# Start-up rework: moves Pool's share of the first weight splits and input squares to ScalarE and VectorE, splits the first loads more finely, and computes the input RMS scale with Ln/Exp

A Trainium2 kernel in raw Bass, reviewed for correctness before it was run.

## The reference

~~~python
import math
import jax, jax.numpy as jnp
from jax import lax
import numpy as np
D_MODEL = 2048
BATCH = 1
SEQ = 512
DEPTH = 1
DEC_BATCH = 8
DEC_SEQ = 1
PAST_LEN = 1024
PAGE_SIZE = 128
MIX_WIDTH = D_MODEL
HEAD_DIM = 128
SB_HEADS = (MIX_WIDTH // 2) // HEAD_DIM
CM_DIM = 128
CM_HEADS = (MIX_WIDTH - SB_HEADS * HEAD_DIM) // CM_DIM
SB_W = SB_HEADS * HEAD_DIM
CM_W = CM_HEADS * CM_DIM
IN_W = 3 * SB_W + 2 * CM_W
CHUNK = 128
Q_BLOCK = 128
D_FF = ((8 * D_MODEL // 3 + 255) // 256) * 256
PLE_DIM = 256
EPS = 1e-6
SB_SCALE = 1.0 / math.sqrt(HEAD_DIM)
SB_BIAS_MIN = 2.0
SB_BIAS_MAX = 8.0
kernel_name = "hymba_stickbreak_chunkmlp_decode_step"
def rmsnorm(x, g):
    xf = x.astype(jnp.float32)
    y = xf * lax.rsqrt(jnp.mean(xf * xf, axis=-1, keepdims=True) + EPS)
    return (y * g.astype(jnp.float32)).astype(x.dtype)
def layernorm(x, g, b):
    xf = x.astype(jnp.float32)
    mu = jnp.mean(xf, axis=-1, keepdims=True)
    xc = xf - mu
    y = xc * lax.rsqrt(jnp.mean(xc * xc, axis=-1, keepdims=True) + EPS)
    return (y * g.astype(jnp.float32) + b.astype(jnp.float32)).astype(x.dtype)
def mixer_inputs(h, g_mix, w_in, g_q, g_k, sgu_ln_g, sgu_ln_b):
    B, L, _ = h.shape
    z = rmsnorm(h, g_mix) @ w_in
    q, k, v, u, vc = jnp.split(z, [SB_W, 2 * SB_W, 3 * SB_W, 3 * SB_W + CM_W], axis=-1)
    q = rmsnorm(q.reshape(B, L, SB_HEADS, HEAD_DIM), g_q)
    k = rmsnorm(k.reshape(B, L, SB_HEADS, HEAD_DIM), g_k)
    v = v.reshape(B, L, SB_HEADS, HEAD_DIM)
    u = jax.nn.gelu(u, approximate=False).reshape(B, L, CM_HEADS, CM_DIM)
    vc = jax.nn.gelu(vc, approximate=False).reshape(B, L, CM_HEADS, CM_DIM)
    vc = layernorm(vc, sgu_ln_g, sgu_ln_b)
    return q, k, v, u, vc
def stick_breaking(q, k, v, sb_bias, q_pos, k_pos):
    z = jnp.einsum('bqhd,bkhd->bhqk', q.astype(jnp.float32), k.astype(jnp.float32)) * SB_SCALE
    z = z + sb_bias.astype(jnp.float32)[None, :, None, None]
    causal = k_pos[None, :] < q_pos[:, None]
    log_keep = jnp.where(causal, jax.nn.log_sigmoid(-z), 0.0)
    after = lax.cumsum(log_keep, axis=3, reverse=True) - log_keep
    a = jnp.where(causal, jnp.exp(jax.nn.log_sigmoid(z) + after), 0.0)
    return jnp.einsum('bhqk,bkhd->bqhd', a, v.astype(jnp.float32)).astype(v.dtype)
def stick_breaking_prompt(q, k, v, sb_bias):
    B, L, H, D = q.shape
    nb = L // Q_BLOCK
    qb = q.reshape(B, nb, Q_BLOCK, H, D).transpose(1, 0, 2, 3, 4)
    pos = jnp.arange(L, dtype=jnp.int32)
    qpos_b = pos.reshape(nb, Q_BLOCK)
    out = lax.map(lambda args: stick_breaking(args[0], k, v, sb_bias, args[1], pos), (qb, qpos_b))
    return out.transpose(1, 0, 2, 3, 4).reshape(B, L, H, D)
def chunk_mlp(u, vn, w_s, b_s):
    B, L, H, D = vn.shape
    pad = (-L) % CHUNK
    vp = jnp.pad(vn, ((0, 0), (0, pad), (0, 0), (0, 0)))
    nc = (L + pad) // CHUNK
    vch = vp.reshape(B, nc, CHUNK, H, D)
    mask = jnp.tril(jnp.ones((CHUNK, CHUNK), dtype=bool))
    wm = jnp.where(mask[None], w_s, 0.0)
    mixed = jnp.einsum('hts,bcshd->bcthd', wm, vch) + b_s.T[:, :, None]
    mixed = mixed.reshape(B, nc * CHUNK, H, D)[:, :L]
    return (u * mixed).astype(u.dtype)
def layer_out(h, o_sb, o_cm, p, g_out_sb, g_out_cm, w_out, g_ffn, w_gate, w_up, w_down,
              g_ple, w_ple_gate, w_ple_proj):
    B, L, _ = h.shape
    o = jnp.concatenate([rmsnorm(o_sb.reshape(B, L, SB_W), g_out_sb),
                         rmsnorm(o_cm.reshape(B, L, CM_W), g_out_cm)], axis=-1)
    h = h + o @ w_out
    f = rmsnorm(h, g_ffn)
    h = h + (jax.nn.silu(f @ w_gate) * (f @ w_up)) @ w_down
    h = h + jax.nn.sigmoid(rmsnorm(h, g_ple) @ w_ple_gate) * (p @ w_ple_proj)
    return h
def setup_inputs(seed: int = 0) -> dict:
    key = jax.random.key(seed)
    ks = jax.random.split(key, 32)
    n_pages = PAST_LEN // PAGE_SIZE
    n_used = DEC_BATCH * n_pages
    n_phys = n_used + max(1, n_used // 4)
    def nrm(k, shape, s):
        return jax.random.normal(k, shape, jnp.float32) * s
    def gain(k, shape):
        return 1.0 + 0.1 * jax.random.normal(k, shape, jnp.float32)
    page_table = jax.random.permutation(ks[4], n_phys)[:n_used].reshape(DEC_BATCH, n_pages).astype(jnp.int32)
    sb_bias = (-jnp.linspace(SB_BIAS_MIN, SB_BIAS_MAX, SB_HEADS, dtype=jnp.float32)[None, :]
               + nrm(ks[25], (DEPTH, SB_HEADS), 0.1))
    return {
        "x_prompt": nrm(ks[0], (BATCH, SEQ, D_MODEL), 1.0),
        "x_sample": nrm(ks[1], (DEC_BATCH, DEC_SEQ, D_MODEL), 1.0),
        "cache_k": nrm(ks[2], (DEPTH, n_phys, PAGE_SIZE, SB_HEADS, HEAD_DIM), 1.0),
        "cache_v": nrm(ks[3], (DEPTH, n_phys, PAGE_SIZE, SB_HEADS, HEAD_DIM), 1.0),
        "page_table": page_table,
        "p_prompt": nrm(ks[5], (DEPTH, BATCH, SEQ, PLE_DIM), 1.0),
        "p_sample": nrm(ks[6], (DEPTH, DEC_BATCH, DEC_SEQ, PLE_DIM), 1.0),
        "g_mix": gain(ks[7], (DEPTH, D_MODEL)),
        "w_in": nrm(ks[8], (DEPTH, D_MODEL, IN_W), D_MODEL ** -0.5),
        "g_q": gain(ks[9], (DEPTH, HEAD_DIM)),
        "g_k": gain(ks[10], (DEPTH, HEAD_DIM)),
        "sb_bias": sb_bias,
        "sgu_ln_g": gain(ks[11], (DEPTH, CM_HEADS, CM_DIM)),
        "sgu_ln_b": nrm(ks[12], (DEPTH, CM_HEADS, CM_DIM), 0.02),
        "w_s": nrm(ks[13], (DEPTH, CM_HEADS, CHUNK, CHUNK), CHUNK ** -0.5),
        "b_s": gain(ks[14], (DEPTH, CM_HEADS, CHUNK)),
        "g_out_sb": gain(ks[15], (DEPTH, SB_W)),
        "g_out_cm": gain(ks[16], (DEPTH, CM_W)),
        "w_out": nrm(ks[17], (DEPTH, MIX_WIDTH, D_MODEL), MIX_WIDTH ** -0.5),
        "g_ffn": gain(ks[18], (DEPTH, D_MODEL)),
        "w_gate": nrm(ks[19], (DEPTH, D_MODEL, D_FF), D_MODEL ** -0.5),
        "w_up": nrm(ks[20], (DEPTH, D_MODEL, D_FF), D_MODEL ** -0.5),
        "w_down": nrm(ks[21], (DEPTH, D_FF, D_MODEL), D_FF ** -0.5),
        "g_ple": gain(ks[22], (DEPTH, D_MODEL)),
        "w_ple_gate": nrm(ks[23], (DEPTH, D_MODEL, D_MODEL), D_MODEL ** -0.5),
        "w_ple_proj": nrm(ks[24], (DEPTH, PLE_DIM, D_MODEL), PLE_DIM ** -0.5),
    }
def reference(x_prompt, x_sample, cache_k, cache_v, page_table, p_prompt, p_sample,
              g_mix, w_in, g_q, g_k, sb_bias, sgu_ln_g, sgu_ln_b, w_s, b_s, g_out_sb, g_out_cm,
              w_out, g_ffn, w_gate, w_up, w_down, g_ple, w_ple_gate, w_ple_proj):
    dec_b, dec_len = x_sample.shape[0], x_sample.shape[1]
    past_len = page_table.shape[1] * cache_k.shape[2]
    q_pos_s = past_len + jnp.arange(dec_len, dtype=jnp.int32)
    k_pos_s = jnp.arange(past_len + dec_len, dtype=jnp.int32)
    hp, hs = x_prompt, x_sample
    kp_l, vp_l, ks_l, vs_l, cs_l = [], [], [], [], []
    for i in range(DEPTH):
        qp, kp, vp, up, cp = mixer_inputs(hp, g_mix[i], w_in[i], g_q[i], g_k[i], sgu_ln_g[i], sgu_ln_b[i])
        o_sb_p = stick_breaking_prompt(qp, kp, vp, sb_bias[i])
        o_cm_p = chunk_mlp(up, cp, w_s[i], b_s[i])
        hp = layer_out(hp, o_sb_p, o_cm_p, p_prompt[i], g_out_sb[i], g_out_cm[i], w_out[i],
                       g_ffn[i], w_gate[i], w_up[i], w_down[i], g_ple[i], w_ple_gate[i], w_ple_proj[i])
        qs, kn, vn, us, cs = mixer_inputs(hs, g_mix[i], w_in[i], g_q[i], g_k[i], sgu_ln_g[i], sgu_ln_b[i])
        k_past = cache_k[i][page_table].reshape(dec_b, past_len, SB_HEADS, HEAD_DIM)
        v_past = cache_v[i][page_table].reshape(dec_b, past_len, SB_HEADS, HEAD_DIM)
        k_all = jnp.concatenate([k_past.astype(kn.dtype), kn], axis=1)
        v_all = jnp.concatenate([v_past.astype(vn.dtype), vn], axis=1)
        o_sb_s = stick_breaking(qs, k_all, v_all, sb_bias[i], q_pos_s, k_pos_s)
        o_cm_s = chunk_mlp(us, cs, w_s[i], b_s[i])
        hs = layer_out(hs, o_sb_s, o_cm_s, p_sample[i], g_out_sb[i], g_out_cm[i], w_out[i],
                       g_ffn[i], w_gate[i], w_up[i], w_down[i], g_ple[i], w_ple_gate[i], w_ple_proj[i])
        kp_l.append(kp)
        vp_l.append(vp)
        ks_l.append(kn)
        vs_l.append(vn)
        cs_l.append(cs)
    k_prompt_new = jnp.stack(kp_l)
    v_prompt_new = jnp.stack(vp_l)
    k_sample_new = jnp.stack(ks_l)
    v_sample_new = jnp.stack(vs_l)
    chunk_v_sample = jnp.stack(cs_l)
    return (hp, hs, k_prompt_new, v_prompt_new, k_sample_new, v_sample_new, chunk_v_sample)
_drawn_inputs = setup_inputs
def setup_inputs(seed=0):
    import zlib
    import numpy as np
    out = dict(_drawn_inputs(seed))
    spreads = {}
    factors = {'sgu_ln_b': 2.908, 'g_ple': 4.359}
    for name, (base, spread) in spreads.items():
        noise = np.random.default_rng([zlib.crc32(name.encode()), seed]).standard_normal(out[name].shape)
        drawn = base * np.exp(spread * noise) if base else spread * noise
        out[name] = __import__('jax').numpy.asarray(drawn.astype(out[name].dtype))
    for name, factor in factors.items():
        out[name] = (out[name] * factor).astype(out[name].dtype)
    return out
~~~

## The kernel before

This version passed the check below.

Parts that the change does not touch are left out, as marked.

~~~python
from collections import namedtuple
from contextlib import ExitStack
import concourse.bass as bass
from concourse import mybir
F32 = mybir.dt.float32
F32R = mybir.dt.float32r
I32 = mybir.dt.int32
ALU = mybir.AluOpType
ACT = mybir.ActivationFunctionType
AXIS = mybir.AxisListType
P = 128
D_MODEL = 2048
PROMPT = 512
SAMPLES = 8
TOK = PROMPT + SAMPLES
HALF = TOK // 2
HEADS = 8
PAGES = 8
N_PHYS = 80
D_FF = 5632
EPS = 1e-6
SCALE = float(P) ** -0.5
KT = D_MODEL // P
SLOTS = 16
FFN_GROUP = 4
FFN_CHUNKS = D_FF // P // FFN_GROUP
U_MLP = HEADS
U_KV = U_MLP + 2 * HEADS
U_OUT = U_KV + 2 * HEADS
U_OUT_SB = U_OUT + 8
U_FFN = U_OUT_SB + 8
U_LOOP = U_FFN + 2 * FFN_GROUP
CHUNK_UNITS = 3 * FFN_GROUP
U_LAST_DOWN = U_LOOP + CHUNK_UNITS * (FFN_CHUNKS - 1)
U_PROJ = U_LAST_DOWN + FFN_GROUP
U_GATE = U_PROJ + 2
T_OUT = U_OUT
T_OUT_SB = T_OUT + KT
T_FFN = T_OUT_SB + KT
GROUPS = KT // 2
PAIR = 7
CHUNK_JOBS = 4 * PAIR + 2 * FFN_GROUP
CHUNK_ENDS = 4 * PAIR + KT
CHUNK_LOADS = 3 * FFN_GROUP
RAW_SLOTS = 3
JOB0 = 2 * U_FFN
STAGES = 4
Pair = namedtuple("Pair", "job end pair load")
Down = namedtuple("Down", "job end load")
PROJ_JOBS = 4
FIRST = [Pair(PROJ_JOBS + PAIR * i, KT + PAIR * i, i, 2 + 2 * i) for i in range(4)]
# ... lines 52 to 62 left out
LOOP = chunk(PROJ_JOBS + 4 * PAIR, KT + 4 * PAIR, 4, 2 + 8)
NEXT = chunk(LOOP[0].job + CHUNK_JOBS, LOOP[0].end + CHUNK_ENDS, 8, LOOP[0].load + CHUNK_LOADS)[0]
LAST_IT = FFN_CHUNKS - 2
LAST_DOWN = Down(NEXT.job + CHUNK_JOBS * LAST_IT, NEXT.end + CHUNK_ENDS * LAST_IT,
                 NEXT.load + CHUNK_LOADS * LAST_IT)
GATE_JOB = LAST_DOWN.job + 2 * FFN_GROUP
GATE_END = LAST_DOWN.end + KT
GATE_LOAD = LAST_DOWN.load + FFN_GROUP
def tiles_before(u):
    if u <= U_OUT:
        return u
    if u <= U_FFN:
        return T_OUT + 2 * (u - U_OUT)
    return T_FFN + u - U_FFN
X_PIECES = [0, 2, 4, 8, 12, 16]
POOL_SQUARES = 6
X_SQUARES = KT - POOL_SQUARES
POOL_LO = 2
K_PER = (3, 2)
CONSTS = 11
RING = 2
CM_ROOT = U_OUT - 2
SB_ROOT = U_OUT + 5
SB_SPLITS = {U_OUT_SB - 3 + i: range(3 * i, min(3 * i + 3, HEADS)) for i in range(3)}
K_PERIOD = 10
K_WIDE = K_PER[0] * (U_KV - K_PERIOD)
N_PAGES = SAMPLES * PAGES
def k_period(j):
    return K_PERIOD + j // K_PER[0] if j < K_WIDE else U_KV + (j - K_WIDE) // K_PER[1]
LAST_K = [k_period(PAGES * b + PAGES - 1) for b in range(SAMPLES)]
SUM_END = [p + 1 + (p + 1) % 2 for p in LAST_K]
V_FIRST = [16, 19, 22, 25, 28, 31, 34, 38]
V_SLOTS = 3
# ... lines 96 to 100 left out
V_UNITS = [u for u in range(V_FIRST[0], V_FIRST[-1] + 3) if v_pages(u)]
DIAG = lambda kb: slice(kb * P, (kb + 1) * P)
OFF = {0: 512, 1: 1024, 2: 896}
CELLS = 1280
def k_pages(period):
    return [j for j in range(N_PAGES) if k_period(j) == period]
K_SLOT = [j % 3 if j < K_WIDE else j % 2 for j in range(N_PAGES)]
# ... lines 108 to 113 left out
def build(nc, w_units, x_t, p_t, cache_k, cache_v, page_table, g_mix, g_out, g_ffn, g_ple, g_q, g_k,
          ln_g, ln_b, w_s_t, b_s, sb_bias, w_s00, y_t, k_t, v_t, chunk_v_t):
    h_dram = nc.dram_tensor("h_dram", (P, KT, TOK), F32, kind="Internal").ap()
    proj_dram = nc.dram_tensor("proj_dram", (P, KT, TOK), F32, kind="Internal").ap()
    q_rows_dram = nc.dram_tensor("q_rows_dram", (SAMPLES, HEADS * P), F32, kind="Internal").ap()
    with ExitStack() as ctx:
        def sb(name, shape, dt=F32, where=ctx):
            return where.enter_context(nc.sbuf_tensor(name, shape, dt))
        def sem(name):
            return ctx.enter_context(nc.semaphore(name))
# ... lines 124 to 153 left out
        H_KEYS, H_PAGES = 6, 12
# ... lines 155 to 216 left out
        out_ps = ctx.enter_context(nc.psum_tensor("out_ps", [P, 4, 512], F32))
        pair_ps = ctx.enter_context(nc.psum_tensor("pair_ps", [P, 2, 512], F32))
        tok_ps = ctx.enter_context(nc.psum_tensor("tok_ps", [P, 512], F32))
        mix_ps = ctx.enter_context(nc.psum_tensor("mix_ps", [P, 512], F32))
# ... lines 221 to 236 left out
        def quad(half_k, half_t, g):
            first = GROUPS * half_k + 4 * g
            return f[:, first:first + 4, half_t * HALF:(half_t + 1) * HALF]
        def halves(x):
            return x.rearrange("p (a n) -> p a n", a=2)
        gate_acc = (pair_ps[:, 0, 0:HALF], pair_ps[:, 1, 0:HALF], tok_ps[:, 0:HALF])
        up_acc = (mix_ps[:, 0:HALF], out_ps[:, 1, 0:HALF], out_ps[:, 0, 0:HALF])
        pair = pair_ps[:, :, 0:HALF]
        def last_ps(t):
            return tile_ps(t) if t else pair
        pair_flat = pair_ps[:, :, :].rearrange("p a n -> p (a n)")
        x_in = [sem(f"x_in{i}") for i in range(len(X_PIECES) - 1)]
        w_in = [sem(f"w_in{i}") for i in range(RAW_SLOTS)]
        w_in_first = sem("w_in_first")
        gain_in = sem("gain_in")
        consts_in = sem("consts_in")
        table_in = sem("table_in")
        k_in = [sem(f"k_in{i}") for i in range(3)]
        v_in = [sem(f"v_in{i}") for i in range(V_SLOTS)]
        q_rows_out = sem("q_rows_out")
        q_rows_in = sem("q_rows_in")
# ... lines 258 to 314 left out
        up_read = sem("up_read")
        up_done = sem("up_done")
        taken = sem("taken")
        act_lo_done = sem("act_lo_done")
        h_final = sem("h_final")
        built = sem("built")
        pool_lo_done = sem("pool_lo_done")
        pool_sum_done = sem("pool_sum_done")
        pool_step = sem("pool_step")
        v_used = sem("v_used")
        v_read = sem("v_read")
        h_sum_done = sem("h_sum_done")
        cm_sum_done = sem("cm_sum_done")
        sb_sum_done = sem("sb_sum_done")
# ... lines 329 to 349 left out
        def reads_before(kind, u):
            return tok_jobs.index((kind, u))
        block = ctx.enter_context(nc.Block())
        @block.sync
        def _(sp):
            def load_unit(u):
                if u in (2, 3):
                    sp.wait_ge(lo_done, u - 1)
                    sp.wait_ge(pool_lo_done, u - 1)
                elif u > 3:
                    sp.wait_ge(lo_done, 2 * u - 2 - POOL_LO)
                src = w_units[u] if u < U_FFN else w_units[U_PROJ + u - U_FFN]
                sp.dma_start(w_raw[:, u % 2, :], src).then_inc(w_in[u % 2], 16)
            def load_x(i):
                tiles = slice(X_PIECES[i], X_PIECES[i + 1])
                sp.dma_start(h[:, tiles, :], x_t[:, tiles, :]).then_inc(x_in[i], 16)
            def load_q_rows(b):
                if b:
# ... lines 368 to 377 left out
                    sp.wait_ge(k_used, k_before(j) + 1)
                sp.dma_start(k_slot(j),
                             cache_k[bass.ds(page, 1), :, :].rearrange("a p n -> (a p) n"))\
                    .then_inc(k_in[K_SLOT[j]], 16)
            load_x(0)
            half = SLOTS * P // 2
            sp.dma_start(w_raw[:, 0, 0:half], w_units[0, :, 0:half]).then_inc(w_in_first, 16)
            load_x(1)
            sp.dma_start(w_raw[:, 0, half:], w_units[0, :, half:]).then_inc(w_in[0], 16)
            for i in range(2, len(X_PIECES) - 1):
                load_x(i)
            load_unit(1)
            sp.dma_start(table[:, :], page_table).then_inc(table_in, 16)
            for dst, src in ((gain_out[:, :], g_out), (gain_ffn[:, :], g_ffn),
                             (gain_ple[:, :], g_ple), (gain_q[:, :], g_q), (gain_k[:, :], g_k),
                             (lng[:, :], ln_g), (lnb[:, :], ln_b), (w_mix[:, :, :], w_s_t),
# ... lines 394 to 400 left out
            for u in range(U_FFN):
# ... lines 402 to 432 left out
                if u == U_OUT_SB + 4:
                    sp.wait_ge(p_lo_done, 2)
                    sp.dma_start(raw(2), w_units[U_FFN]).then_inc(w_in[2], 16)
                if u > U_OUT_SB:
                    for k in range(2 * (u - U_OUT_SB - 1), 2 * (u - U_OUT_SB)):
                        sp.wait_ge(h_final, k + 1)
                        sp.dma_start(h_dram[:, k, :], h[:, k, :]).then_inc(h_kept[k % STAGES], 16)
            def keep_h(k):
                sp.wait_ge(h_final, k + 1)
                sp.dma_start(h_dram[:, k, :], h[:, k, :]).then_inc(h_kept[k % STAGES], 16)
            def after_low(job, it=0):
                sp.wait_ge(lo_done, it * CHUNK_JOBS + (JOB0 + job + 1 - POOL_LO))
            def after_sums(pair, it=0):
                sp.wait_ge(w_summed, it * 16 + 4 * (pair + 1))
            def load(i, unit, it=0):
                if isinstance(it, int):
                    src = w_units[unit + it * CHUNK_UNITS]
                else:
# ... lines 451 to 524 left out
        def _(pool):
            steps = [0]
            def chained(ins):
                steps[0] += 1
                ins.then_inc(pool_step, 1)
                pool.wait_ge(pool_step, steps[0])
            chained(pool.memset(ones[:, :], 1.0))
            chained(pool.memset(eps[:, :], EPS))
            chained(pool.memset(cm_r[:, :], 0.0))
            chained(pool.memset(sb_r[:, :], 0.0))
            chained(pool.affine_select(out=later[:, :], in_=ones[:, :], compare_op=ALU.is_gt, fill=0.0,
                                       base=0, pattern=[[-1, P]], channel_multiplier=1))
            chained(pool.affine_select(out=causal[:, :], in_=ones[:, :], compare_op=ALU.is_gt, fill=0.0,
                                       base=0, pattern=[[1, P]], channel_multiplier=-1))
            chained(pool.affine_select(out=ident[:, :], in_=ones[:, :], compare_op=ALU.is_equal,
                                       fill=0.0, base=0, pattern=[[-1, P]], channel_multiplier=1))
            pool.memset(one[:, :], 1.0).then_inc(built, 1)
            def low_w(u, j):
                pool.wait_ge(hi_done, 2 * u + j + 1)
                cols = slice(j * 8 * P, (j + 1) * 8 * P)
                pool.tensor_tensor(w_lo[:, u, cols], w_raw[:, u, cols], w_hi[:, u, cols], ALU.subtract)\
                    .then_inc(pool_lo_done, 1)
            def square_input(k):
                ins = pool.tensor_tensor(x_sq[:, k, :], h[:, k, :], h[:, k, :], ALU.mult)
                chained(ins)
                if k:
                    ins = pool.tensor_tensor(x_sq[:, 0, :], x_sq[:, 0, :], x_sq[:, k, :], ALU.add)
                    if k == POOL_SQUARES - 1:
                        ins.then_inc(pool_sum_done, 1)
                    else:
                        chained(ins)
            pool.wait_ge(x_in[0], 16)
            square_input(0)
            low_w(0, 1)
            pool.wait_ge(x_in[1], 16)
            square_input(1)
            square_input(2)
            square_input(3)
            pool.wait_ge(x_in[2], 16)
            square_input(4)
            low_w(1, 1)
            square_input(5)
            pool.wait_ge(consts_in, CONSTS * 16)
            pool.affine_select(out=w_mix[:, :, :], in_=w_mix[:, :, :], compare_op=ALU.is_ge, fill=0.0,
                               base=0, pattern=[[0, HEADS], [1, P]], channel_multiplier=-1)\
                .then_inc(built, 1)
            def load_v(j):
                page = pool.value_load(table[0:1, j:j + 1], min_val=0, max_val=N_PHYS - 1)
# ... lines 573 to 576 left out
                pool.dma_start(v_slot(j),
                               cache_v[bass.ds(page, 1), :, :].rearrange("a p n -> (a p) n"))\
                    .then_inc(v_in[j % V_SLOTS], 16)
            def add_squares(x, total, cols, done=pool_step):
                chained(pool.tensor_tensor(pool_sq[:, cols], x, x, ALU.mult))
                ins = pool.tensor_tensor(total[:, cols], total[:, cols], pool_sq[:, cols], ALU.add)
                if done is pool_step:
                    chained(ins)
                else:
                    ins.then_inc(done, 1)
                    pool.wait_ge(done, 1)
            jobs = [(v_unit(j - V_SLOTS) + 0.8, "load", j) for j in range(V_SLOTS, N_PAGES)]
# ... lines 589 to 591 left out
            pool.wait_ge(x_lo_done, KT)
            pool.wait_ge(sq_done, X_SQUARES)
            for j in range(V_SLOTS):
                load_v(j)
            for _, kind, i in sorted(jobs):
# ... lines 597 to 601 left out
                else:
                    pool.wait_ge(tok_read, reads_before("av", U_KV + 3 + 2 * i) + 1)
                    add_squares(q[:, i, 0:PROMPT], sb_r, slice(0, PROMPT))
            pool.wait_ge(v_read, len(V_UNITS))
            for i in range(HEADS):
                add_squares(q[:, i, PROMPT:TOK], sb_r, slice(PROMPT, TOK),
                            sb_sum_done if i == HEADS - 1 else pool_step)
            def sum_squares(n, k, square):
                pool.wait_ge(sq_done, X_SQUARES + 3 * HEADS + n * KT + k + 1)
                if k:
                    ins = pool.tensor_tensor(h_sum[:, :], h_sum[:, :], square, ALU.add)
                else:
                    ins = pool.tensor_copy(h_sum[:, :], square)
                ins.then_inc(h_sum_done, 1)
                pool.wait_ge(h_sum_done, n * KT + k + 1)
            for k in range(KT):
# ... lines 618 to 625 left out
                    pool.dma_start(h_dram[:, m:m + 2, :], staging[:, slot:slot + 2, :], accum_op=ALU.add)\
                        .then_inc(h_added[slot // 2], 16)
            for k in range(KT):
                sum_squares(1, k, h_sq[:, k % 2, :])
        @block.scalar
        def _(act):
            act.dma_start(gain_mix[:, :], g_mix).then_inc(gain_in, 16)
            steps = [0]
            def chained(ins):
                steps[0] += 1
                ins.then_inc(act_step, 1)
                act.wait_ge(act_step, steps[0])
            def high_w(u, j):
                cols = slice(j * 8 * P, (j + 1) * 8 * P)
                act.activation(w_hi[:, u % 2, cols], w_raw[:, u % 2, cols], ACT.Copy).then_inc(hi_done, 1)
            def split_w(u):
                act.wait_ge(w_in[u % 2], 16 * (u // 2 + 1))
# ... lines 643 to 646 left out
            def split(dst, src, gain):
                act.activation(dst, src, ACT.Copy, scale=gain).then_inc(x_hi_done, 1)
            def root(n, features, dst):
                act.wait_ge(x_sum_ready, n + 1)
                act.activation(halves(dst), pair, ACT.Sqrt, bias=eps[:, 0:1], scale=1.0 / features)\
                    .then_inc(root_done, 1)
            def load_ln_exp():
                act.preload_act_table_set("natural_log_exp_and_others")
            def rstd(n):
# ... lines 656 to 658 left out
                act.wait_ge(ln_done, n + 1)
                act.activation(sq[:, :], sq[:, :], ACT.Exp, scale=-0.5).then_inc(rstd_done, 1)
            def square_head(n, src):
                if n:
                    act.wait_ge(norm_done, n)
                act.activation(sq[:, :], src, ACT.Square).then_inc(sq_done, 1)
            def logits(i):
                act.wait_ge(z_ready, i + 1)
# ... lines 667 to 670 left out
                act.activation(z[:, 1024:CELLS], mix_ps[:, 0:CELLS - 1024], ACT.Identity,
                               bias=bias[:, i:i + 1], scale=SCALE).then_inc(z_done, 1)
            def take_turned(u):
                act.wait_ge(turned, turns.index(u) + 1)
                act.activation(v_tok[:, :, :].rearrange("p c n -> p (c n)"), tok_ps[:, :], ACT.Copy)\
                    .then_inc(tok_read, 1)
            def take_attention(i):
                act.wait_ge(av_ready, i + 1)
                act.activation(q[:, i, 0:PROMPT], tok_ps[:, :], ACT.Copy).then_inc(tok_read, 1)
            def soften(jobs):
                for l, zz, _ in jobs:
# ... lines 682 to 684 left out
                for l, _, done in jobs:
                    act.activation(l, l, ACT.Ln, bias=one[:, 0:1]).then_inc(done, 1)
            def weights_of_sample(u):
                if u - 1 in SUM_END:
                    b = SUM_END.index(u - 1)
                    act.wait_ge(arg_s_done, b + 1)
                    if b >= 3:
                        act.wait_ge(v_used, PAGES * (b - 2))
                    act.activation(a_s[:, b % 3, :], z_s[:, :], ACT.Exp).then_inc(a_s_done, 1)
            def sample_job(u):
                if u not in SUM_END:
# ... lines 696 to 698 left out
            def square_residual(k):
                act.wait_ge(h_final, k + 1)
                act.activation(f[:, k, :], h[:, k, :], ACT.Square).then_inc(sq_done, 1)
            def weigh_residual(k):
                act.wait_ge(h_sum_done, k + 1)
                act.activation(f[:, k, :], h[:, k, :], ACT.Copy, scale=gain_ffn[:, k:k + 1]).then_inc(f_done, 1)
            act.wait_ge(built, 1)
            act.activation(y[:, 0, 0:1], one[:, 0:1], ACT.Copy)
            act.wait_ge(gain_in, 16)
            for k in range(KT):
                if k in X_PIECES:
                    act.wait_ge(x_in[X_PIECES.index(k)], 16)
                split(x_hi[:, k, :], h[:, k, :], gain_mix[:, k:k + 1])
                if k == 1:
                    act.wait_ge(w_in_first, 16)
                    high_w(0, 0)
                if k == 3:
                    act.wait_ge(w_in[0], 16)
                    high_w(0, 1)
            split_w(1)
            for k in range(POOL_SQUARES, KT):
                act.activation(x_sq[:, k, :], h[:, k, :], ACT.Square).then_inc(sq_done, 1)
            split_w(2)
            chained(act.activation(y[:, 0, 1:2], one[:, 0:1], ACT.Sqrt))
            act.wait_ge(built, 2)
            root(0, D_MODEL, x_r[:, :])
            load_ln_exp()
            for u in range(1, U_FFN):
                t = u - 1
                if u <= U_MLP:
                    if u == 2:
                        split_w(u + 1)
                    act.wait_ge(out_read, t + 1)
# ... lines 732 to 760 left out
                elif u < U_OUT and u % 2 == 1:
# ... lines 762 to 765 left out
                    if i:
                        act.wait_ge(arg_done, i)
                        act.activation(z[:, :], z[:, :], ACT.Exp).then_inc(a_done, 1)
                        weights_of_sample(u)
                    rstd(2 * HEADS + i)
# ... lines 771 to 789 left out
                elif u == U_OUT + 2:
                    split_w(u + 1)
                    act.wait_ge(arg_done, HEADS)
                    act.activation(z[:, :], z[:, :], ACT.Exp).then_inc(a_done, 1)
                else:
                    split_w(u + 1)
# ... lines 796 to 802 left out
                if u == U_OUT_SB + 2:
                    act.wait_ge(p_in, 16)
                    act.wait_ge(v_out, 16 * HEADS)
                    for k in range(2):
                        act.activation(p_hi[:, k, :], p_raw[:, k, :], ACT.Copy).then_inc(p_hi_done, 1)
                if u == CM_ROOT:
                    root(1, HEADS * P, cm_r[:, :])
# ... lines 810 to 816 left out
            def take_proj(n):
                act.wait_ge(ended, n + 1)
                if n >= STAGES:
                    act.wait_ge(proj_out[n % STAGES], 16 * (n // STAGES))
                act.activation(halves(proj_stage[:, n % STAGES, :]), tile_ps(n), ACT.Copy).then_inc(proj_taken, 1)
            def high_op(i, g, src, built_at):
                act.wait_ge(op_built, built_at + g + 1)
                act.activation(ops[i][0][:, 4 * g:4 * g + 4, :], src, ACT.Copy).then_inc(op_hi_done, 1)
            def after_end(end, it=0):
                act.wait_ge(ended, it * CHUNK_ENDS + end)
            def high(job, src):
                act.activation(half_slot(w_hi, job), src, ACT.Copy).then_inc(hi_done, 1)
            def high_raw(job, i, half, it=0):
                act.wait_ge(*landed(i, it))
                high(job, raw(i)[:, half * GROUPS * P:(half + 1) * GROUPS * P])
# ... lines 832 to 851 left out
            def copy_part(n, acc):
                act.activation(part[:, n, :], acc, ACT.Copy).then_inc(copied, 1)
            def pair_of_tiles(item, after, acc, it=0, begun=False):
                x_acc, y_acc, z_acc = acc
# ... lines 856 to 879 left out
                if up:
# ... lines 881 to 883 left out
                    n = item.pair % 4 // 2
                    act.activation(act_hi[:, 2 * n:2 * n + 2, :], yg[:, :, :], ACT.Copy).then_inc(act_hi_done, 1)
                else:
                    if item.pair:
# ... lines 888 to 984 left out
            for j in range(2 * FFN_GROUP):
                for k in range(2 * j, 2 * j + 2):
# ... lines 987 to 994 left out
                    if k >= 2:
                        act.wait_ge(h_sum_done, KT + k - 1)
                    act.activation(h_sq[:, k % 2, :], h[:, k, :], ACT.Square).then_inc(sq_done, 1)
            load_ln_exp()
            act.wait_ge(x_sum_ready, 5)
            chained(act.activation(halves(h_r[:, :]), pair, ACT.Ln, bias=eps[:, 0:1], scale=1.0 / D_MODEL))
            act.activation(h_r[:, :], h_r[:, :], ACT.Exp, scale=-0.5).then_inc(root_done, 1)
            for m in range(KT):
                if m + 2 < KT:
# ... lines 1004 to 1009 left out
        def _(dve):
            count = {}
            def chained(ins, done=vec_step):
                count[done.name] = count.get(done.name, 0) + 1
                ins.then_inc(done, 1)
                dve.wait_ge(done, count[done.name])
            def low_w(u, j):
                dve.wait_ge(hi_done, 2 * u + j + 1)
                cols = slice(j * 8 * P, (j + 1) * 8 * P)
                dve.tensor_tensor(w_lo[:, u % 2, cols], w_raw[:, u % 2, cols], w_hi[:, u % 2, cols],
                                  ALU.subtract).then_inc(lo_done, 1)
            n_split = [0]
            def low_x(slot, src, gain):
                n_split[0] += 1
                dve.wait_ge(x_hi_done, n_split[0])
                dve.scalar_tensor_tensor(out=x_lo[:, slot, :], in0=src, scalar=gain, in1=x_hi[:, slot, :],
                                         op0=ALU.mult, op1=ALU.subtract).then_inc(x_lo_done, 1)
            def invert(n, dst):
                dve.wait_ge(root_done, n + 1)
                chained(dve.reciprocal(dst, dst), r_done)
            def normalise(n, dst, src, gain, done=norm_done):
# ... lines 1031 to 1066 left out
            def take_values(u):
# ... lines 1068 to 1074 left out
                else:
                    dve.wait_ge(v_read, V_UNITS.index(u))
                    dve.tensor_tensor(sums, sums, o_s_ps(u), ALU.add).then_inc(v_read, 1)
            def weigh_sample(b):
                dve.wait_ge(later_s_ready, b + 1)
# ... lines 1080 to 1109 left out
                take(T_OUT + n, sq[:, :], r[:, :])
                chained(dve.tensor_tensor(h[:, m, :], h[:, m, :], sq[:, :], ALU.add),
                        h_final if n >= KT else vec_step)
            dve.wait_ge(gain_in, 16)
            for k in range(KT):
                low_x(k, h[:, k, :], gain_mix[:, k:k + 1])
                if k == 1:
                    low_w(0, 0)
            low_w(1, 0)
            first = POOL_SQUARES
            for k in range(first + 2, KT, 2):
                dve.wait_ge(sq_done, k + 2 - first)
                chained(dve.tensor_tensor(x_sq[:, first:first + 2, :], x_sq[:, first:first + 2, :],
                                          x_sq[:, k:k + 2, :], ALU.add))
            chained(dve.tensor_tensor(x_r[:, :], x_sq[:, first, :], x_sq[:, first + 1, :], ALU.add))
            dve.wait_ge(pool_sum_done, 1)
            chained(dve.tensor_tensor(x_r[:, :], x_r[:, :], x_sq[:, 0, :], ALU.add), sum_done)
            low_w(2, 0)
            low_w(2, 1)
            dve.wait_ge(built, 2)
            invert(0, x_r[:, :])
            for u in range(1, U_FFN):
                t = u - 1
                pages = list(k_pages(u))
                def score_next(early=False):
                    if pages and not (early and pages[0] % PAGES in (0, PAGES - 1)):
                        score_page(pages.pop(0))
# ... lines 1137 to 1236 left out
            out_tile(2 * KT - 1, sb_r)
            def low(job, src, it=0):
                dve.wait_ge(hi_done, it * CHUNK_JOBS + (JOB0 + job + 1))
                dve.tensor_tensor(half_slot(w_lo, job), src, half_slot(w_hi, job), ALU.subtract)\
                    .then_inc(lo_done, 1)
            def after_low(job, it=0):
                dve.wait_ge(lo_done, it * CHUNK_JOBS + (JOB0 + job + 1 - POOL_LO))
            def low_raw(job, i, half, it=0):
                low(job, raw(i)[:, half * GROUPS * P:(half + 1) * GROUPS * P], it)
            def half_of(i, half):
                return raw(i)[:, half * GROUPS * P:(half + 1) * GROUPS * P]
            def add_weights(dst, x, w):
                dve.tensor_tensor(dst, x, w, ALU.add).then_inc(w_summed, 1)
            def prepare(item, stage, it=0):
                if isinstance(item, Down):
# ... lines 1252 to 1271 left out
            def join(dst, x, w):
                dve.tensor_tensor(dst, x, w, ALU.add).then_inc(joined, 1)
            def pair_of_tiles(item, after, acc, it=0, begun=False):
                x_acc, y_acc, z_acc = acc
# ... lines 1276 to 1295 left out
                if up:
                    dve.wait_ge(ended, it * CHUNK_ENDS + (item.end + 7))
                    dve.scalar_tensor_tensor(out=yg[:, 1, 0:HALF], in0=x_acc, scalar=-1.0, in1=yg[:, 1, 0:HALF],
                                             op0=ALU.mult, op1=ALU.mult).then_inc(up_read, 1)
                    dve.scalar_tensor_tensor(out=yg[:, 1, HALF:TOK], in0=part[:, 2, :], scalar=-1.0,
                                             in1=yg[:, 1, HALF:TOK], op0=ALU.mult, op1=ALU.mult)\
                        .then_inc(up_done, 1)
                prepare(after, 4, it)
                if up:
                    n = item.pair % 4 // 2
                    dve.wait_ge(act_hi_done, it * 2 + (item.pair // 2 + 1))
                    dve.tensor_tensor(act_lo[:, 2 * n:2 * n + 2, :], yg[:, :, :], act_hi[:, 2 * n:2 * n + 2, :],
                                      ALU.subtract).then_inc(act_lo_done, 1)
            def down_weights(item, after, it):
                for j in range(2 * FFN_GROUP):
# ... lines 1311 to 1316 left out
            def scale_op(half_k, half_t, g):
                x = quad(half_k, half_t, g)
                r = h_r[:, half_t * HALF:(half_t + 1) * HALF].unsqueeze(1).to_broadcast([P, 4, HALF])
                dve.tensor_tensor(x, x, r, ALU.mult).then_inc(op_built, 1)
            def combine_op(dst, x, scale, other, after):
                dve.wait_ge(op_built, after)
                dve.scalar_tensor_tensor(out=dst, in0=x, scalar=scale, in1=other, op0=ALU.mult, op1=ALU.subtract)\
# ... lines 1324 to 1331 left out
            add_weights(w_sum[:, :], half_of(first.load + 1, 0), half_of(first.load + 1, 1))
            dve.wait_ge(root_done, 4)
            dve.wait_ge(f_done, KT - 1)
            for g in range(2):
# ... lines 1336 to 1394 left out
            for j in range(2 * FFN_GROUP):
                for k in range(2 * j, 2 * j + 2):
                    if k % 4 == 0:
                        dve.wait_ge(h_back[k // 4], 16)
                    dve.wait_ge(ended, LAST_DOWN.end + k + 1)
                    dve.tensor_tensor(halves(h[:, k, :]), halves(h[:, k, :]), last_ps(k), ALU.add).then_inc(taken, 1)
                    if k:
                        low_x(k - 1, h[:, k - 1, :], gain_ple[:, k - 1:k])
# ... lines 1403 to 1406 left out
            low_x(KT - 1, h[:, KT - 1, :], gain_ple[:, KT - 1:KT])
            dve.wait_ge(root_done, 5)
            for m in range(KT):
                if m % HEADS == 0:
                    dve.wait_ge(proj_in_done[m // HEADS], 16)
                dve.wait_ge(ended, GATE_END + m + 1)
                dve.tensor_tensor(halves(y_gate[:, :]), tile_ps(m), halves(h_r[:, :]), ALU.mult).then_inc(taken, 1)
                if m + 2 < KT:
                    low_gate(2 * m + 4)
# ... lines 1416 to 1420 left out
        def _(pe):
# ... lines 1422 to 1428 left out
                                       start=first and n == 0, stop=last and n == len(terms) - 1)
                if last:
                    mm.then_inc(out_done, 1)
            def unit(u, tiles, operand, each=None, between={}):
                per = SLOTS // tiles
                for b in range(SLOTS):
                    if b % 8 == 0 and u >= 2:
                        pe.wait_ge(lo_done, 2 * u + b // 8 + 1 - POOL_LO)
                    elif b % 8 == 0:
                        pe.wait_ge(pool_lo_done if b else lo_done, u + 1)
                    if b in between:
                        between[b]()
                    t = tiles_before(u) + b // per
                    if b % per == 0 and t >= 2:
                        pe.wait_ge(out_read, t - 1)
                    if each:
# ... lines 1445 to 1449 left out
            def wait_free(free, reader):
                if free[0]:
                    pe.wait_ge(*free[0])
                free[0] = reader
            def sum_features(x, ready, done, reader):
                pe.wait_ge(ready, done)
                wait_free(pair_free, reader)
# ... lines 1457 to 1460 left out
            def sum_head(n):
                sum_features(sq, sq_done, X_SQUARES + n + 1, (ln_done, n + 1)).then_inc(ms_ready, 1)
            def turn(src, u, ready, done):
                pe.wait_ge(ready, done)
# ... lines 1465 to 1468 left out
            def mix(i):
                pe.wait_ge(built, 2)
                pe.wait_ge(tok_read, reads_before("turn", U_MLP + 2 + 2 * i) + 1)
                wait_free(mix_free, (mix_read, i + 1))
# ... lines 1473 to 1540 left out
            def in_operand(b):
                return x_hi[:, b, :], x_lo[:, b, :]
            unit(0, 1, in_operand, each=lambda b: pe.wait_ge(x_lo_done, b + 1))
            pe.wait_ge(built, 1)
            for u in range(1, U_FFN):
                between = {}
                if u == 1:
                    between[12] = lambda: sum_features(x_r, sum_done, 1, (root_done, 1))\
                        .then_inc(x_sum_ready, 1)
                elif u <= U_MLP:
                    between[8] = lambda n=u - 1 if u > 2 else 0: sum_head(n)
                elif u < U_KV and u % 2 == 1:
                    i = (u - U_MLP - 1) // 2
                    between[6] = lambda i=i: sum_features(vg, gelu_done, 2 * i + 1, (centred, i + 1))\
# ... lines 1555 to 1563 left out
                elif u <= U_OUT:
                    between[8] = lambda u=u: turn(y[:, 1, :], u, out_read, u)
                    if u == CM_ROOT:
                        between[10] = lambda: sum_features(cm_r, cm_sum_done, 1, (root_done, 2))\
                            .then_inc(x_sum_ready, 1)
                elif u == U_OUT + 2:
                    between[10] = lambda: attend(HEADS - 1, U_OUT + 1)
                elif u == SB_ROOT:
                    between[2] = lambda: sum_features(sb_r, sb_sum_done, 1, (root_done, 3))\
                        .then_inc(x_sum_ready, 1)
                for at, j in zip((14, 11, 7), reversed(v_pages(u))):
                    between[at] = lambda j=j, u=u: weigh_values(j, u)
# ... lines 1576 to 1579 left out
                else:
                    slot0 = HEADS if u < U_OUT_SB else 0
                    n0 = KT if u < U_OUT_SB else KT + HEADS
                    unit(u, 2, lambda b: in_operand(slot0 + b % 8), between=between,
                         each=(lambda b: pe.wait_ge(x_lo_done, n0 + b % 8 + 1))
                         if u in (U_OUT, U_OUT_SB) else None)
                if u == 2:
# ... lines 1587 to 1597 left out
                    mix((u - U_MLP - 2) // 2)
                elif U_KV < u < U_OUT and u % 2 == 1:
                    scores((u - U_KV - 1) // 2)
                elif u == U_OUT + 1:
                    sum_later(HEADS - 1)
            def after_low(job, it=0):
                pe.wait_ge(lo_done, it * CHUNK_JOBS + (JOB0 + job + 1 - POOL_LO))
            def plain_block(job, b, tile, hi, lo, first, last):
                cols = slice(b * P, (b + 1) * P)
                w_h, w_l = half_slot(w_hi, job)[:, cols], half_slot(w_lo, job)[:, cols]
                for n, (w, x) in enumerate(((w_h, hi), (w_h, lo), (w_l, hi))):
                    for a in range(2):
                        mm = pe.matmul(tile[:, a, :], w, x[:, a * HALF:(a + 1) * HALF],
# ... lines 1611 to 1652 left out
            for n in range(KT):
# ... lines 1654 to 1662 left out
                if n == 2:
                    sum_features(h_sum, h_sum_done, KT, (root_done, 4)).then_inc(x_sum_ready, 1)
            pe.wait_ge(root_done, 4)
            pe.wait_ge(tok_read, len(tok_jobs))
            pair_of_tiles(FIRST[0], gate_acc)
            pe.wait_ge(proj_taken, KT)
# ... lines 1669 to 1671 left out
            for it in range(FFN_CHUNKS - 1):
# ... lines 1673 to 1675 left out
                pe.wait_ge(joined, it * 12 + 3 * (g0.pair))
                down_tiles(down, lambda t: pe.wait_ge(staged, it * KT + (t - 1)) if t >= 2 else None, it)
                pair_of_tiles(u0, up_acc, it, staged_before=it * KT + KT)
                pair_of_tiles(g1, gate_acc, it)
# ... lines 1680 to 1703 left out
            for m in range(KT):
                pe.wait_ge(taken, KT + m - 1)
                for b in range(SLOTS):
# ... lines 1707 to 1713 left out
                    if m == 0 and b == 12:
                        sum_features(h_sum, h_sum_done, 2 * KT, (root_done, 5)).then_inc(x_sum_ready, 1)
def kernel(x_prompt, x_sample, cache_k, cache_v, page_table, p_prompt, p_sample, g_mix, w_in, g_q, g_k,
           sb_bias, sgu_ln_g, sgu_ln_b, w_s, b_s, g_out_sb, g_out_cm, w_out, g_ffn, w_gate, w_up, w_down,
# ... lines 1718 to 1770 left out
    aps = {k: nc.dram_tensor(k, v.shape, mybir.dt.from_np(v.dtype), kind="ExternalInput").ap()
           for k, v in arrays.items()}
    aps |= {k: nc.dram_tensor(k, s, F32, kind="ExternalOutput").ap() for k, s in outs.items()}
# ... lines 1774 to 1785 left out
~~~

## The change

The change shortens the path to the first matmul and takes Pool's elementwise work out of the start. The first two weight blocks arrive through ScalarE's DMA queue and are split on their own, so TensorE can begin after 256 columns instead of 1024. ScalarE now squares all sixteen input tiles, and VectorE adds them and makes every low weight part, so `POOL_LO` disappears from the counts. The input's reciprocal RMS is `exp(-0.5 ln(mean + eps))`, which keeps one activation table resident and removes the VectorE reciprocal.

~~~diff
--- before.py
+++ after.py
@@ -73,12 +73,11 @@
         return u
     if u <= U_FFN:
         return T_OUT + 2 * (u - U_OUT)
     return T_FFN + u - U_FFN
-X_PIECES = [0, 2, 4, 8, 12, 16]
-POOL_SQUARES = 6
-X_SQUARES = KT - POOL_SQUARES
-POOL_LO = 2
+X_PIECES = [0, 2, 4, 6, 8, 12, 16]
+X_SQUARES = KT
+FIRST_COLS = 2 * P
 K_PER = (3, 2)
 CONSTS = 11
 RING = 2
 CM_ROOT = U_OUT - 2
@@ -247,8 +246,9 @@
         pair_flat = pair_ps[:, :, :].rearrange("p a n -> p (a n)")
         x_in = [sem(f"x_in{i}") for i in range(len(X_PIECES) - 1)]
         w_in = [sem(f"w_in{i}") for i in range(RAW_SLOTS)]
         w_in_first = sem("w_in_first")
+        w_in_half = sem("w_in_half")
         gain_in = sem("gain_in")
         consts_in = sem("consts_in")
         table_in = sem("table_in")
         k_in = [sem(f"k_in{i}") for i in range(3)]
@@ -317,10 +317,12 @@
         taken = sem("taken")
         act_lo_done = sem("act_lo_done")
         h_final = sem("h_final")
         built = sem("built")
-        pool_lo_done = sem("pool_lo_done")
-        pool_sum_done = sem("pool_sum_done")
+        x_r_ready = sem("x_r_ready")
+        first_hi_done = sem("first_hi_done")
+        first_lo_done = sem("first_lo_done")
+        ones_built = sem("ones_built")
         pool_step = sem("pool_step")
         v_used = sem("v_used")
         v_read = sem("v_read")
         h_sum_done = sem("h_sum_done")
@@ -352,13 +354,10 @@
         block = ctx.enter_context(nc.Block())
         @block.sync
         def _(sp):
             def load_unit(u):
-                if u in (2, 3):
-                    sp.wait_ge(lo_done, u - 1)
-                    sp.wait_ge(pool_lo_done, u - 1)
-                elif u > 3:
-                    sp.wait_ge(lo_done, 2 * u - 2 - POOL_LO)
+                if u >= 2:
+                    sp.wait_ge(lo_done, 2 * u - 2)
                 src = w_units[u] if u < U_FFN else w_units[U_PROJ + u - U_FFN]
                 sp.dma_start(w_raw[:, u % 2, :], src).then_inc(w_in[u % 2], 16)
             def load_x(i):
                 tiles = slice(X_PIECES[i], X_PIECES[i + 1])
@@ -380,12 +379,13 @@
                              cache_k[bass.ds(page, 1), :, :].rearrange("a p n -> (a p) n"))\
                     .then_inc(k_in[K_SLOT[j]], 16)
             load_x(0)
             half = SLOTS * P // 2
-            sp.dma_start(w_raw[:, 0, 0:half], w_units[0, :, 0:half]).then_inc(w_in_first, 16)
+            sp.dma_start(w_raw[:, 0, FIRST_COLS:half], w_units[0, :, FIRST_COLS:half]).then_inc(w_in_half, 16)
             load_x(1)
+            load_x(2)
             sp.dma_start(w_raw[:, 0, half:], w_units[0, :, half:]).then_inc(w_in[0], 16)
-            for i in range(2, len(X_PIECES) - 1):
+            for i in range(3, len(X_PIECES) - 1):
                 load_x(i)
             load_unit(1)
             sp.dma_start(table[:, :], page_table).then_inc(table_in, 16)
             for dst, src in ((gain_out[:, :], g_out), (gain_ffn[:, :], g_ffn),
@@ -440,9 +440,9 @@
             def keep_h(k):
                 sp.wait_ge(h_final, k + 1)
                 sp.dma_start(h_dram[:, k, :], h[:, k, :]).then_inc(h_kept[k % STAGES], 16)
             def after_low(job, it=0):
-                sp.wait_ge(lo_done, it * CHUNK_JOBS + (JOB0 + job + 1 - POOL_LO))
+                sp.wait_ge(lo_done, it * CHUNK_JOBS + (JOB0 + job + 1))
             def after_sums(pair, it=0):
                 sp.wait_ge(w_summed, it * 16 + 4 * (pair + 1))
             def load(i, unit, it=0):
                 if isinstance(it, int):
@@ -527,9 +527,10 @@
             def chained(ins):
                 steps[0] += 1
                 ins.then_inc(pool_step, 1)
                 pool.wait_ge(pool_step, steps[0])
-            chained(pool.memset(ones[:, :], 1.0))
+            pool.memset(ones[:, :], 1.0).then_inc(ones_built, 1)
+            pool.wait_ge(ones_built, 1)
             chained(pool.memset(eps[:, :], EPS))
             chained(pool.memset(cm_r[:, :], 0.0))
             chained(pool.memset(sb_r[:, :], 0.0))
             chained(pool.affine_select(out=later[:, :], in_=ones[:, :], compare_op=ALU.is_gt, fill=0.0,
@@ -538,33 +539,8 @@
                                        base=0, pattern=[[1, P]], channel_multiplier=-1))
             chained(pool.affine_select(out=ident[:, :], in_=ones[:, :], compare_op=ALU.is_equal,
                                        fill=0.0, base=0, pattern=[[-1, P]], channel_multiplier=1))
             pool.memset(one[:, :], 1.0).then_inc(built, 1)
-            def low_w(u, j):
-                pool.wait_ge(hi_done, 2 * u + j + 1)
-                cols = slice(j * 8 * P, (j + 1) * 8 * P)
-                pool.tensor_tensor(w_lo[:, u, cols], w_raw[:, u, cols], w_hi[:, u, cols], ALU.subtract)\
-                    .then_inc(pool_lo_done, 1)
-            def square_input(k):
-                ins = pool.tensor_tensor(x_sq[:, k, :], h[:, k, :], h[:, k, :], ALU.mult)
-                chained(ins)
-                if k:
-                    ins = pool.tensor_tensor(x_sq[:, 0, :], x_sq[:, 0, :], x_sq[:, k, :], ALU.add)
-                    if k == POOL_SQUARES - 1:
-                        ins.then_inc(pool_sum_done, 1)
-                    else:
-                        chained(ins)
-            pool.wait_ge(x_in[0], 16)
-            square_input(0)
-            low_w(0, 1)
-            pool.wait_ge(x_in[1], 16)
-            square_input(1)
-            square_input(2)
-            square_input(3)
-            pool.wait_ge(x_in[2], 16)
-            square_input(4)
-            low_w(1, 1)
-            square_input(5)
             pool.wait_ge(consts_in, CONSTS * 16)
             pool.affine_select(out=w_mix[:, :, :], in_=w_mix[:, :, :], compare_op=ALU.is_ge, fill=0.0,
                                base=0, pattern=[[0, HEADS], [1, P]], channel_multiplier=-1)\
                 .then_inc(built, 1)
@@ -628,8 +604,9 @@
             for k in range(KT):
                 sum_squares(1, k, h_sq[:, k % 2, :])
         @block.scalar
         def _(act):
+            act.dma_start(w_raw[:, 0, 0:FIRST_COLS], w_units[0, :, 0:FIRST_COLS]).then_inc(w_in_first, 16)
             act.dma_start(gain_mix[:, :], g_mix).then_inc(gain_in, 16)
             steps = [0]
             def chained(ins):
                 steps[0] += 1
@@ -701,29 +678,35 @@
                 act.activation(f[:, k, :], h[:, k, :], ACT.Square).then_inc(sq_done, 1)
             def weigh_residual(k):
                 act.wait_ge(h_sum_done, k + 1)
                 act.activation(f[:, k, :], h[:, k, :], ACT.Copy, scale=gain_ffn[:, k:k + 1]).then_inc(f_done, 1)
-            act.wait_ge(built, 1)
-            act.activation(y[:, 0, 0:1], one[:, 0:1], ACT.Copy)
+            load_ln_exp()
             act.wait_ge(gain_in, 16)
             for k in range(KT):
                 if k in X_PIECES:
                     act.wait_ge(x_in[X_PIECES.index(k)], 16)
                 split(x_hi[:, k, :], h[:, k, :], gain_mix[:, k:k + 1])
+                if k == 0:
+                    act.wait_ge(w_in_first, 16)
+                    act.activation(w_hi[:, 0, 0:FIRST_COLS], w_raw[:, 0, 0:FIRST_COLS], ACT.Copy)\
+                        .then_inc(first_hi_done, 1)
                 if k == 1:
-                    act.wait_ge(w_in_first, 16)
-                    high_w(0, 0)
-                if k == 3:
+                    act.wait_ge(w_in_half, 16)
+                    act.activation(w_hi[:, 0, FIRST_COLS:8 * P], w_raw[:, 0, FIRST_COLS:8 * P], ACT.Copy)\
+                        .then_inc(hi_done, 1)
+                if k == 5:
                     act.wait_ge(w_in[0], 16)
                     high_w(0, 1)
             split_w(1)
-            for k in range(POOL_SQUARES, KT):
+            for k in range(KT):
                 act.activation(x_sq[:, k, :], h[:, k, :], ACT.Square).then_inc(sq_done, 1)
             split_w(2)
-            chained(act.activation(y[:, 0, 1:2], one[:, 0:1], ACT.Sqrt))
             act.wait_ge(built, 2)
-            root(0, D_MODEL, x_r[:, :])
-            load_ln_exp()
+            act.wait_ge(x_sum_ready, 1)
+            act.activation(halves(x_r[:, :]), pair, ACT.Ln, bias=eps[:, 0:1], scale=1.0 / D_MODEL)\
+                .then_inc(root_done, 1)
+            act.wait_ge(root_done, 1)
+            act.activation(x_r[:, :], x_r[:, :], ACT.Exp, scale=-0.5).then_inc(x_r_ready, 1)
             for u in range(1, U_FFN):
                 t = u - 1
                 if u <= U_MLP:
                     if u == 2:
@@ -1112,23 +1095,27 @@
                         h_final if n >= KT else vec_step)
             dve.wait_ge(gain_in, 16)
             for k in range(KT):
                 low_x(k, h[:, k, :], gain_mix[:, k:k + 1])
+                if k == 0:
+                    dve.wait_ge(first_hi_done, 1)
+                    dve.tensor_tensor(w_lo[:, 0, 0:FIRST_COLS], w_raw[:, 0, 0:FIRST_COLS], w_hi[:, 0, 0:FIRST_COLS],
+                                      ALU.subtract).then_inc(first_lo_done, 1)
                 if k == 1:
-                    low_w(0, 0)
+                    dve.wait_ge(hi_done, 1)
+                    dve.tensor_tensor(w_lo[:, 0, FIRST_COLS:8 * P], w_raw[:, 0, FIRST_COLS:8 * P],
+                                      w_hi[:, 0, FIRST_COLS:8 * P], ALU.subtract).then_inc(lo_done, 1)
+                if k == 6:
+                    low_w(0, 1)
             low_w(1, 0)
-            first = POOL_SQUARES
-            for k in range(first + 2, KT, 2):
-                dve.wait_ge(sq_done, k + 2 - first)
-                chained(dve.tensor_tensor(x_sq[:, first:first + 2, :], x_sq[:, first:first + 2, :],
-                                          x_sq[:, k:k + 2, :], ALU.add))
-            chained(dve.tensor_tensor(x_r[:, :], x_sq[:, first, :], x_sq[:, first + 1, :], ALU.add))
-            dve.wait_ge(pool_sum_done, 1)
-            chained(dve.tensor_tensor(x_r[:, :], x_r[:, :], x_sq[:, 0, :], ALU.add), sum_done)
+            low_w(1, 1)
+            for k in range(2, KT, 2):
+                dve.wait_ge(sq_done, k + 2)
+                chained(dve.tensor_tensor(x_sq[:, 0:2, :], x_sq[:, 0:2, :], x_sq[:, k:k + 2, :], ALU.add))
+            chained(dve.tensor_tensor(x_r[:, :], x_sq[:, 0, :], x_sq[:, 1, :], ALU.add), sum_done)
             low_w(2, 0)
             low_w(2, 1)
-            dve.wait_ge(built, 2)
-            invert(0, x_r[:, :])
+            dve.wait_ge(x_r_ready, 1)
             for u in range(1, U_FFN):
                 t = u - 1
                 pages = list(k_pages(u))
                 def score_next(early=False):
@@ -1239,9 +1226,9 @@
                 dve.wait_ge(hi_done, it * CHUNK_JOBS + (JOB0 + job + 1))
                 dve.tensor_tensor(half_slot(w_lo, job), src, half_slot(w_hi, job), ALU.subtract)\
                     .then_inc(lo_done, 1)
             def after_low(job, it=0):
-                dve.wait_ge(lo_done, it * CHUNK_JOBS + (JOB0 + job + 1 - POOL_LO))
+                dve.wait_ge(lo_done, it * CHUNK_JOBS + (JOB0 + job + 1))
             def low_raw(job, i, half, it=0):
                 low(job, raw(i)[:, half * GROUPS * P:(half + 1) * GROUPS * P], it)
             def half_of(i, half):
                 return raw(i)[:, half * GROUPS * P:(half + 1) * GROUPS * P]
@@ -1431,12 +1418,12 @@
                     mm.then_inc(out_done, 1)
             def unit(u, tiles, operand, each=None, between={}):
                 per = SLOTS // tiles
                 for b in range(SLOTS):
-                    if b % 8 == 0 and u >= 2:
-                        pe.wait_ge(lo_done, 2 * u + b // 8 + 1 - POOL_LO)
-                    elif b % 8 == 0:
-                        pe.wait_ge(pool_lo_done if b else lo_done, u + 1)
+                    if u == 0 and b == 0:
+                        pe.wait_ge(first_lo_done, 1)
+                    elif b % 8 == 0 or u == 0 and b == FIRST_COLS // P:
+                        pe.wait_ge(lo_done, 2 * u + b // 8 + 1)
                     if b in between:
                         between[b]()
                     t = tiles_before(u) + b // per
                     if b % per == 0 and t >= 2:
@@ -1544,9 +1531,9 @@
             pe.wait_ge(built, 1)
             for u in range(1, U_FFN):
                 between = {}
                 if u == 1:
-                    between[12] = lambda: sum_features(x_r, sum_done, 1, (root_done, 1))\
+                    between[14] = lambda: sum_features(x_r, sum_done, 1, (root_done, 1))\
                         .then_inc(x_sum_ready, 1)
                 elif u <= U_MLP:
                     between[8] = lambda n=u - 1 if u > 2 else 0: sum_head(n)
                 elif u < U_KV and u % 2 == 1:
@@ -1600,9 +1587,9 @@
                     scores((u - U_KV - 1) // 2)
                 elif u == U_OUT + 1:
                     sum_later(HEADS - 1)
             def after_low(job, it=0):
-                pe.wait_ge(lo_done, it * CHUNK_JOBS + (JOB0 + job + 1 - POOL_LO))
+                pe.wait_ge(lo_done, it * CHUNK_JOBS + (JOB0 + job + 1))
             def plain_block(job, b, tile, hi, lo, first, last):
                 cols = slice(b * P, (b + 1) * P)
                 w_h, w_l = half_slot(w_hi, job)[:, cols], half_slot(w_lo, job)[:, cols]
                 for n, (w, x) in enumerate(((w_h, hi), (w_h, lo), (w_l, hi))):
~~~

## The check

The check is the build for the chip, then a run in the instruction-level simulator with its race detector on. The run must end, and the outputs must be finite and agree with the reference within bounds. The ways it can end:

A. it passes
B. a data race: two accesses to the same memory (SBUF, PSUM or DRAM) that nothing orders, a PSUM bank conflict among them
C. a semaphore race: a wait that different increments can meet, or an increment or clear that is not ordered with a wait and can change what the wait sees
D. deadlock or hang: instructions wait on each other for ever, whether the build finds the cycle, the simulator stops, or the run times out
E. NaN or inf turns up in an output or on the way
F. wrong values: finite, but they differ from the reference by more than the check allows
G. a read of memory that was never written or still holds another tile's data, or an access out of bounds
H. the build refuses the kernel: no space, an operand or instruction that the hardware rules do not allow, or a check of the builder such as low-precision accumulation
I. the chip stops the program with an error

## The review, before the run

**Low-part counts.** `lo_done` is now incremented only by VectorE.
- Unit 0 gives 1 (columns 256 to 1023) and 2 (`low_w(0, 1)` at `k == 6`). Unit 1 gives 3 and 4, unit 2 gives 5 and 6. So unit u ends at 2u+2.
- `load_unit(u)` waits for `2 * u - 2`, which is the end of unit u-2, the previous owner of `w_raw[:, u % 2]`.
- TensorE in unit 0 waits for `first_lo_done` 1 at b=0, `lo_done` 1 at b=2 and `lo_done` 2 at b=8. In unit 1 it waits for 3 and 4. Each wait covers exactly the blocks read next.
- All three `after_low` helpers shown drop `POOL_LO` together.

**High-part counts.** The 256-column piece uses `first_hi_done`. The rest of half 0 makes `hi_done` 1 and `high_w(0, 1)` makes it 2. The formula `2 * u + j + 1` still holds for later units, and so does `JOB0`.

**First weight unit in `w_raw`.** The three DMAs cover columns 0:256, 256:1024 and 1024:2048, which are disjoint, each with its own semaphore. ScalarE waits for each before reading. VectorE is ordered after them through the high semaphores. The overwrite by unit 2 follows `lo_done` 2, after every ScalarE and VectorE read of the slot.

**Input pieces.** Six pieces use six `x_in` semaphores. ScalarE waits at k = 0, 2, 4, 6, 8 and 12, so every tile has landed before it is read. VectorE follows through `x_hi_done`.

**Squares.** ScalarE makes 16 increments and `X_SQUARES = KT`, so later sums based on `X_SQUARES` shift consistently. VectorE waits for `k + 2` before adding tiles k and k+1, up to 16, and every add is chained. Pool's first `load_v` waits for `x_lo_done` 16 and `sq_done` 16, which covers all reads of `h`, whichever tiles the pages reuse.

**The scale.** TensorE reads `x_r` after `sum_done`. ScalarE overwrites it after `x_sum_ready` 1, then waits on `root_done` 1 before the in-place Exp. VectorE waits for `x_r_ready`. `root_done` is raised by Ln, the last reader of `pair`, so TensorE's `(root_done, 1)` release of its two banks is right. The later inversions still see 2 and 3.

**Removed waits.** VectorE no longer waits for `built` 2 itself, but ScalarE does so before it raises `x_r_ready`. The constants and gains therefore remain ordered before VectorE's loop. ScalarE uses `eps` and `one` only after `built` 2. `ones` is complete before the Pool instructions that read it, and TensorE still waits for `built` 1.

**Deadlock.** TensorE stops at unit 1, b=14, for `sum_done`. That needs VectorE's four early `low_w` calls and ScalarE's squares, and ScalarE issues those before `split_w(2)`. `split_w(2)` needs unit 2's load, which needs only `lo_done` 2. If it also waits for a matmul, that is unit 0, which precedes the stop. No cycle appears. Moving `between` from 12 to 14 hits no other entry, since value pages start at unit 16.

**Numerics.** The mean square of the input is near 1, so Ln is small and Exp is evaluated near 0. The same construction already serves `rstd` and `h_r`. The Trainium skill's ScalarE activation page lists a set holding both exp and ln, with cheap functions as filler in every set, so the early preload suits Copy and Square.

**Space and uninitialised reads.** No new SBUF or PSUM tensor appears. The net semaphore change is four more. The dropped writes to `y` were only table warm-ups.

**Least trust.** `r_done` loses its first increment because `invert(0, ...)` is gone. `chained` counts for itself, so `cm_r` and `sb_r` stay consistent. An absolute wait on `r_done` in a left-out line could hang. The visible readers use `root_done`, and a per-token scale along the free axis belongs to VectorE. Second is whatever shares storage with `x_sq[:, 0:6]`, now written by ScalarE. VectorE's last read of it precedes `x_r_ready`, so a later user ordered behind VectorE's loop is safe.

A 78%, B 6%, C 2%, D 7%, E 1%, F 2%, G 1%, H 2%, I 1%.

Forecast: A

## The result

The version passed the check. It also gave the right result on a Trainium2 chip.

## Why

The check passed and the Trainium2 run was right, so the orderings below held as written. No variant with one of these lines missing is shown. Each slip named here is read from the code and is not run.

**One counter for the low parts.** VectorE now makes every low part, and raises `lo_done` for all but the first 256 columns. Unit 0 contributes two increments: the subtraction of columns 256 to 1023, then `low_w(0, 1)`. Units 1 and 2 contribute two each, so unit u ends at 2u+2.
- `sp.wait_ge(lo_done, 2 * u - 2)` is the end of unit u-2, which last held `w_raw[:, u % 2]`.
- TensorE's `2 * u + b // 8 + 1` asks for exactly the half it is about to read.
- By the end of the first `U_FFN` units the count is 2 * `U_FFN`, which is `JOB0`, so the three `after_low` helpers need no offset.
- A leftover offset of 2, the old `POOL_LO`, in any of these would have let that wait pass two halves early.

**The small first piece stays off that counter.** Columns 0:256 use `first_hi_done` and `first_lo_done`. Had they raised `hi_done` and `lo_done` as well, every later absolute count would have been one too low, and waits would have passed before their data was ready. TensorE waits for `first_lo_done` at b=0 and, through `b == FIRST_COLS // P`, for `lo_done` 1 at b=2. Without that second wait, blocks 2 to 7 of `w_lo` would have had no wait of their own, only the `x_lo_done` waits on VectorE instructions issued after the subtraction; whether those would do is not shown.

**Three loads into one slot.** The pieces 0:256, 256:1024 and 1024:2048 have the semaphores `w_in_first`, `w_in_half` and `w_in[0]`. The Trainium skill's DMA page warns that two transfers in flight on one semaphore can meet a wait before the first has landed. `w_in[0]` receives its second 16 only from unit 2, whose load waits for `lo_done` 2. That lies behind ScalarE's wait for the first 16.

**Squares.** ScalarE squares the tiles in order, one `sq_done` each. VectorE waits for `k + 2` before it adds tiles k and k+1, so the last wait is for 16. `X_SQUARES = KT` moves the later readers of `sq_done` by the same amount. Had it stayed at 10, the later `sq_done` waits based on it would have passed six increments early.

**The scale in `x_r`.** The chain is VectorE's `sum_done`, TensorE's matmul, `x_sum_ready`, Ln into `x_r`, `root_done`, Exp in place, `x_r_ready`, VectorE. Two signals are used. `root_done` is raised by Ln, the last reader of `pair`, and releases its two banks. `x_r_ready` is raised by Exp, when the value is final. A VectorE wait on `root_done` 1 would not have ordered it after Exp. ScalarE's own `act.wait_ge(root_done, 1)` orders the in-place read after the write.

**The removed `built` wait.** Pool raises `built` to 2 after `consts_in`. ScalarE waits for it before `x_r_ready`, and VectorE waits for that. VectorE is therefore still ordered after the constants.

**No cycle.** TensorE stops at unit 1, b=14, for `sum_done`. ScalarE issues all sixteen squares before `split_w(2)`, and VectorE reaches the sum before `low_w(2, 0)`. Neither needs anything TensorE does after the stop.

The bodies of `split_w` and `sum_features` and the users of `r_done` are left out in part. That they agree is known from the pass alone. Whether the start became faster is not shown.

## On a chip

The Trainium skill's ScalarE page says that a function missing from the active table set raises no fault and gives wrong, smooth results, and that exp carries a 400-ULP budget, so the early `load_ln_exp()` and the new Ln/Exp scale were worth a chip run. Nothing shown says whether the simulator models either. The reported chip run gave the right result, for the inputs it was given.

## The review in hindsight

The forecast was right. The deciding step was the count "So unit u ends at 2u+2", checked against the load wait and TensorE's waits. The chain through `x_sum_ready`, `root_done` and `x_r_ready` closed the other new hazard, and the review saw why Ln and Exp raise different semaphores.

The net change of four semaphores holds: `w_in_half`, `x_r_ready`, `first_hi_done`, `first_lo_done`, `ones_built` and a sixth `x_in` come in, `pool_lo_done` and `pool_sum_done` go out. One number is wrong, which does not change the verdict. "VectorE's four early `low_w` calls" should be three, `low_w(0, 1)`, `low_w(1, 0)` and `low_w(1, 1)`, plus two subtractions written out in place.

The place given least trust, an absolute wait on `r_done` after its first increment went, could not be closed from the printed lines. The pass rules out a hang there.

## What to carry to other kernels

When work moves from one engine to another, recount every semaphore either engine raised, and check each wait that held an offset for the old split. When a block is cut finer and the extra piece is awaited separately, either give the extra piece its own semaphore or shift every later count; pieces loaded by DMAs in flight together and awaited separately need separate semaphores. When a result takes two instructions, such as Ln then Exp, ask separately which one frees the source and which one makes the result final. When a wait is dropped, name the chain that still carries its ordering.
